# Transformer trunk: gated linear recurrence, differential attention and two MLPs

A Trainium2 kernel in Tile, and a series of changes to it. Each change is traced through the code, then its result is given.

The kernel takes one sequence of 512 tokens and width 1024 through a gated linear recurrence, an MLP, differential attention and a second MLP. Activations and weights are split into high and low float32r parts, and `mm3` sums three products of them in PSUM. Four PSUM banks of tag `mm` serve the projections and four of tag `sm` serve mostly the smaller products; `cp` and `wp` stay allocated throughout, while `hg`, `mlp0`, `at` and `mlp1` are opened one after another. `Plan` interleaves generators by an estimated TensorE clock and by `done` and `until` keys, which fixes the order of the TensorE instructions. Waits between engines and the release of slots follow from the tiles that each instruction reads and writes.

## The inputs

The reference program's inputs, by name, type and shape:

~~~text
x: float32 [1, 512, 1024]
a_norm_pre: float32 [1, 1024]
a_norm_post: float32 [1, 1024]
a_w_in: float32 [1, 1024, 4096]
a_lb: float32 [1, 1024]
a_gate_norm: float32 [1, 128]
a_w_out: float32 [1, 1024, 1024]
kv_norm: float32 [1024]
w_kv: float32 [1024, 2048]
b_norm_pre: float32 [1, 1024]
b_norm_post: float32 [1, 1024]
b_w_q: float32 [1, 1024, 1024]
b_lambda: float32 [1, 4, 64]
b_subln: float32 [1, 128]
b_w_out: float32 [1, 1024, 1024]
rel_bias: float32 [32, 16]
mlp_norm_pre: float32 [2, 1024]
mlp_norm_post: float32 [2, 1024]
mlp_w_up: float32 [2, 1024, 4096]
mlp_w_down: float32 [2, 4096, 1024]
~~~

## The kernel

This version passes the check below.

~~~python
import math
from contextlib import ExitStack
from itertools import chain
import concourse.bass as bass
import concourse.tile as tile
from concourse import mybir
from concourse._compat import with_exitstack
F32 = mybir.dt.float32
F32R = mybir.dt.float32r
I32 = mybir.dt.int32
U8 = mybir.dt.uint8
AF = mybir.ActivationFunctionType
ALU = mybir.AluOpType
AX = mybir.AxisListType
P = 128
D = 1024
S = 512
NH = 8
DFF = 4096
EPS = 1e-6
LAM_INIT = 0.8 - 0.6 * math.exp(-0.3 * 1)
LEVELS = (1, 2, 4, 8, 16, 32, 64)
NB = 640
NMM = 4
CHAIN_AHEAD = 300
G_APRE, G_APOST, G_KV, G_BPRE, G_BPOST = 0, 8, 16, 24, 32
G_MPRE, G_MPOST = (40, 48), (56, 64)
G_LB, G_GATE, G_SUB = 72, 80, 81
G_N = 82
class Plan:
    def __init__(self, tc):
        self.tc, self.t, self.chains, self.done = tc, 0.0, [], set()
    def spawn(self, gen, delay=0.0):
        self.chains.append([self.t + delay, None, gen])
    def until(self, *keys):
        return lambda: all(k in self.done for k in keys)
    def _step(self, c):
        try:
            r = next(c[2])
        except StopIteration:
            return False
        c[0], c[1] = (self.t, r) if callable(r) else (self.t + (r or 0.0), None)
        return True
    def run(self, main):
        m = [0.0, None, main]
        while m or self.chains:
            for c in self.chains:
                if c[0] <= self.t and (c[1] is None or c[1]()):
                    with self.tc.high_priority(offset=CHAIN_AHEAD):
                        if not self._step(c):
                            self.chains.remove(c)
                    break
            else:
                if m and m[0] <= self.t and (m[1] is None or m[1]()):
                    if not self._step(m):
                        m = None
                else:
                    ahead = [c[0] for c in self.chains + ([m] if m else []) if c[0] > self.t]
                    if not ahead:
                        raise RuntimeError("nothing can go on")
                    self.t = min(ahead)
@with_exitstack
def trunk_kernel(ctx: ExitStack, tc: tile.TileContext, x_t, w_qf, w_g, w_i, w_ao, w_k, w_q, w_v, w_bo, w_up, w_dn,
                 gains, lam_p, rel, onehot, ident_d, mask_d, out_t):
    nc = tc.nc
    PSUM = bass.MemoryType.PSUM
    cp = ctx.enter_context(tc.tile_pool(name="cp", bufs=1))
    wp = ctx.enter_context(tc.tile_pool(name="wp", bufs=1))
    pm = ctx.enter_context(tc.tile_pool(name="pm", bufs=1, space=PSUM))
    dr = ctx.enter_context(tc.tile_pool(name="dr", bufs=1, space=bass.MemoryType.DRAM))
    def mmt(name):
        return pm.tile([P, 512], F32, tag="mm", name=name, bufs=NMM)
    def smt(name):
        return pm.tile([P, 512], F32, tag="mm" if NMM == 8 else "sm", name=name, bufs=NMM if NMM == 8 else 8 - NMM)
    v, a, g = nc.vector, nc.scalar, nc.gpsimd
    plan = Plan(tc)
    done, until, spawn = plan.done.add, plan.until, plan.spawn
    class pe:
        @staticmethod
        def matmul(out, lhsT, rhs, **kw):
            n, m = rhs.free_size(), lhsT.free_size()
            load = 0.107 * m / P
            plan.t += 0.0025 + (max(n / 2400, load) if lhsT.dtype == F32R else max(4 * n / 2400, 2 * load))
            nc.tensor.matmul(out, lhsT, rhs, **kw)
        @staticmethod
        def transpose(out, in_, identity):
            plan.t += 0.109
            nc.tensor.transpose(out, in_, identity)
    xhi = [cp.tile([P, 2, S], F32R, name=f"xhi{i}") for i in range(4)]
    xlo = [cp.tile([P, 2, S], F32R, name=f"xlo{i}") for i in range(4)]
    uhi = [cp.tile([P, 2, S], F32R, name=f"uhi{i}") for i in range(4)]
    ulo = [cp.tile([P, 2, S], F32R, name=f"ulo{i}") for i in range(4)]
    gn = cp.tile([P, G_N], F32, name="gn")
    a.dma_start(gn, gains)
    ident = cp.tile([P, P], F32, name="ident")
    a.dma_start(ident, ident_d)
    mask = cp.tile([P, len(LEVELS), 64], U8, name="mask")
    with tc.tile_pool(name="mk", bufs=1) as mk:
        maskf = mk.tile([P, len(LEVELS), 64], F32, name="maskf")
        a.dma_start(maskf, mask_d)
        v.tensor_copy(mask, maskf)
    onesd = cp.tile([P, P], F32, name="onesd")
    v.memset(onesd, 1.0 / D)
    onesh = cp.tile([P, P], F32, name="onesh")
    v.memset(onesh, 1.0 / P)
    ones1 = cp.tile([P, P], F32, name="ones1")
    v.memset(ones1, 1.0)
    lb = cp.tile([P, NH], F32, name="lb")
    oml = cp.tile([P, NH], F32, name="oml")
    rb = cp.tile([P, S], F32, name="rb")
    rcol = cp.tile([P, 4], F32, name="rcol")
    ea = cp.tile([P, 4], F32, name="ea")
    nlam = cp.tile([P, 1], F32, name="nlam")
    subg = cp.tile([P, 1], F32, name="subg")
    bias_dr = dr.tile([16, P, NB], F32, name="bias_dr")
    def load_w(src, ncols, gain, name):
        out = []
        per = 1024 // ncols
        for pr in range(8 // per):
            raw = wp.tile([P, per, ncols], F32, tag="raw", name=f"raw_{name}_{pr}", bufs=4)
            nc.sync.dma_start(raw, src[:, per * pr:per * (pr + 1), :])
            hi = wp.tile([P, per, ncols], F32R, tag="whi", name=f"whi_{name}_{pr}", bufs=8)
            lo = wp.tile([P, per, ncols], F32R, tag="wlo", name=f"wlo_{name}_{pr}", bufs=8)
            if gain is None:
                a.activation(hi, raw, AF.Copy)
                v.tensor_tensor(lo, raw, hi.bitcast(F32), op=ALU.subtract)
            elif gain.shape[1] == 1:
                a.activation(hi, raw, AF.Copy, scale=gain)
                v.scalar_tensor_tensor(lo, raw, gain, hi.bitcast(F32), op0=ALU.mult, op1=ALU.subtract)
            else:
                for j in range(per):
                    gc = gain[:, per * pr + j:per * pr + j + 1]
                    a.activation(hi[:, j, :], raw[:, j, :], AF.Copy, scale=gc)
                    v.scalar_tensor_tensor(lo[:, j, :], raw[:, j, :], gc, hi[:, j, :].bitcast(F32),
                                           op0=ALU.mult, op1=ALU.subtract)
            out += [(hi[:, j, :], lo[:, j, :]) for j in range(per)]
        return out
    def mm3(ps, lh, ll, rh, rl, start, stop, sk=False):
        pe.matmul(ps, lh, rh, start=start, stop=False, skip_group_check=sk)
        pe.matmul(ps, lh, rl, start=False, stop=False, skip_group_check=sk)
        pe.matmul(ps, ll, rh, start=False, stop=stop, skip_group_check=sk)
    def wmm(ps, wt, kt, c0, xh, xl, lo, hi, start, stop, sk=False):
        wh, wl = wt[kt]
        j = kt % 2
        mm3(ps, wh[:, c0:c0 + P], wl[:, c0:c0 + P], xh[kt // 2][:, j, lo:hi], xl[kt // 2][:, j, lo:hi], start, stop, sk)
    def xmm(ps, wt, kt, ncols, t0, start, stop):
        wh, wl = wt[kt]
        j = kt % 2
        mm3(ps, xhi[kt // 2][:, j, t0:t0 + P], xlo[kt // 2][:, j, t0:t0 + P], wh[:, :ncols], wl[:, :ncols], start, stop)
    def rsqrt_col(ms, add, out, scale=1.0):
        n = ms.shape[1]
        x = cp.tile([P, 4], F32, tag="nx", name="nx", bufs=4)[:, :n]
        t = cp.tile([P, 4], F32, tag="nt", name="nt", bufs=4)[:, :n]
        if isinstance(add, float):
            v.tensor_scalar(x, ms, scale, add, op0=ALU.mult, op1=ALU.add)
        else:
            v.scalar_tensor_tensor(x, ms, scale, add, op0=ALU.mult, op1=ALU.add)
        v.tensor_scalar(out.bitcast(I32), x.bitcast(I32), -0.5, 1597463007.0, op0=ALU.mult, op1=ALU.add)
        for _ in range(3):
            v.scalar_tensor_tensor(t, out, -0.5, out, op0=ALU.mult, op1=ALU.mult)
            v.tensor_tensor(t, t, x, op=ALU.mult)
            v.scalar_tensor_tensor(out, t, 1.5, out, op0=ALU.add, op1=ALU.mult)
    def mean_cols(parts, n, ones):
        ps = smt("ps_mc")[:, :n // P]
        for t in range(n // P):
            for i, sq in enumerate(parts):
                pe.matmul(ps[:, t:t + 1], sq[:, t * P:(t + 1) * P], ones[:, 0:1], start=(i == 0), stop=(i == len(parts) - 1))
        return ps
    def diag(y, n, eng):
        dg = cp.tile([P, S], F32, tag="dg", name="dg", bufs=2)[:, :n]
        nt = n // P
        eng.tensor_tensor(dg.rearrange("p (t q) -> p t q", t=nt), ident.unsqueeze(1).to_broadcast([P, nt, P]),
                          y.unsqueeze(2).to_broadcast([P, nt, P]), op=ALU.mult)
        return dg
    def spread(dg, n):
        ps = smt("ps_sp")[:, :n]
        pe.matmul(ps, ones1, dg, start=True, stop=True)
        return ps
    def col(name):
        return cp.tile([P, 4], F32, tag="ny", name=name, bufs=6)
    halves = ((0, 256), (256, 512))
    def bounds(pool, ps_list, zacc, h, gpost, eab, want, name):
        lo, hi = halves[h]
        n = hi - lo
        c0, c1 = lo // P, hi // P
        def tl(tag, nm, bufs):
            return pool.tile([P, 2, n], F32, tag=tag, name=f"{nm}_{name}{h}", bufs=bufs)
        xhs = [xhi[pr][:, :, lo:hi] for pr in range(4)]
        xls = [xlo[pr][:, :, lo:hi] for pr in range(4)]
        hs = []
        for pr in range(4):
            r = tl("hs", f"hs{pr}", 4)
            g.tensor_tensor(r, xhs[pr].bitcast(F32), xls[pr].bitcast(F32), op=ALU.add)
            hs.append(r)
        def sums(srcs, nm):
            acc = tl("ssum", f"ss{nm}", 2)
            for pr in range(4):
                if pr == 0:
                    a.activation(acc, srcs(pr), AF.Square)
                else:
                    sq = tl("sq", f"sq{nm}{pr}", 2)
                    a.activation(sq, srcs(pr), AF.Square)
                    (v if pr == 3 else g).tensor_tensor(acc, acc, sq, op=ALU.add)
            return [acc[:, j, :] for j in range(2)]
        if zacc is not None:
            zs = [z[:, :, lo:hi] for z in zacc]
            def src(pr):
                v.tensor_tensor(zs[pr], ps_list[pr], zs[pr], op=ALU.add)
                return zs[pr]
        else:
            zs = [tl("z", f"z{pr}", 4) for pr in range(4)]
            def src(pr):
                a.activation(zs[pr], ps_list[pr], AF.Copy)
                return zs[pr]
        y = col("y")[:, :n // P]
        parts = sums(src, "p")
        yield 3.5
        ms = mean_cols(parts, n, onesd)
        rsqrt_col(ms, EPS if eab is None else eab[:, c0:c1], y)
        dg = diag(y, n, v)
        yield 3.2
        s = spread(dg, n)
        def new(pr):
            t = zs[pr]
            for j in range(2):
                kt = 2 * pr + j
                v.scalar_tensor_tensor(t[:, j, :], zs[pr][:, j, :], gn[:, gpost + kt:gpost + kt + 1], s,
                                       op0=ALU.mult, op1=ALU.mult)
            (g if want == "out" and pr % 2 == 1 else v).tensor_tensor(t, t, hs[pr], op=ALU.add)
            if want == "out":
                nc.sync.dma_start(out_t.rearrange("(k p) t -> p k t", p=P)[:, 2 * pr:2 * pr + 2, lo:hi], t)
                return
            a.activation(xhs[pr], t, AF.Copy)
            v.tensor_tensor(xls[pr], t, xhs[pr].bitcast(F32), op=ALU.subtract)
            return t
        if want == "out":
            for pr in range(4):
                new(pr)
            done(("out", h))
            return
        parts = sums(new, "n")
        yield 3.5
        done(("x", name, h))
        yield 6.0
        ms = mean_cols(parts, n, onesd)
        if want == "ea":
            v.tensor_scalar(ea[:, c0:c1], ms, EPS, math.sqrt(EPS), op0=ALU.add, op1=ALU.mult)
            v.tensor_tensor(ea[:, c0:c1], ea[:, c0:c1], ea[:, c0:c1], op=ALU.mult)
        else:
            rsqrt_col(ms, EPS, rcol[:, c0:c1])
            dg = diag(rcol[:, c0:c1], n, v)
            yield 3.2
            a.activation(rb[:, lo:hi], spread(dg, n), AF.Copy)
        done(("r", name, h))
    def by_halves(wt, xh, xl, name, before_last=()):
        for h, (lo, hi) in enumerate(halves):
            banks = [mmt(f"{name}_h{h}_{i}") for i in range(4)]
            views = [b.rearrange("p (j t) -> p j t", j=2) for b in banks]
            if h == 0:
                for kt in range(8):
                    if kt in dict(before_last):
                        yield dict(before_last)[kt]
                    for n in range(8):
                        wmm(views[n // 2][:, n % 2, :], wt[n // 4], kt, (n % 4) * P, xh, xl, lo, hi,
                            kt == 0 and n % 2 == 0, kt == 7, True)
                        yield 0
            else:
                for n in range(8):
                    for kt in range(8):
                        wmm(views[n // 2][:, n % 2, :], wt[n // 4], kt, (n % 4) * P, xh, xl, lo, hi, kt == 0, kt == 7)
                        yield 0
            yield views
    def out_proj(wsrc, gain, name, before_last):
        wt = [load_w(wsrc[i], 512, gain, f"{name}{i}") for i in range(2)]
        return by_halves(wt, uhi, ulo, name, before_last)
    def block(pool, proj, gpost, name, layer, want):
        h = 0
        pend = None
        for r in proj:
            if isinstance(r, list):
                spawn(bounds(pool, r, None, h, gpost, None, "ea", name), 0.3)
                h += 1
            else:
                yield r
        zacc = [pool.tile([P, 2, S], F32, name=f"zacc{layer}_{i}") for i in range(4)]
        def split_u(psv, uv_h, uv_l, n):
            shp = [P] + list(psv.shape[1:])
            r = pool.tile(shp, F32, tag="r", name=n, bufs=3)
            a.activation(r, psv, AF.Relu)
            v.tensor_tensor(r, r, r, op=ALU.mult)
            a.activation(uv_h, r, AF.Copy)
            v.tensor_tensor(uv_l, r, uv_h.bitcast(F32), op=ALU.subtract)
        gpre = gn[:, G_MPRE[layer]:G_MPRE[layer] + 8]
        for q in range(4):
            if q == 0:
                wt = [load_w(w_up[layer, i], 512, gpre, f"up{layer}_{i}") for i in range(2)]
                for h, (lo, hi) in enumerate(halves):
                    yield until(("x", name, h))
                    for pr in range(4):
                        ps = mmt(f"up{layer}_{h}_{pr}").rearrange("p (j t) -> p j t", j=2)
                        for j in range(2):
                            n = 2 * pr + j
                            for kt in range(8):
                                wmm(ps[:, j, :], wt[n // 4], kt, (n % 4) * P, xhi, xlo, lo, hi, kt == 0, kt == 7)
                                yield 0
                        split_u(ps, uhi[pr][:, :, lo:hi], ulo[pr][:, :, lo:hi], f"r{layer}_{h}_{pr}")
            else:
                for i in range(2):
                    wt = load_w(w_up[layer, 2 * q + i], 512, gpre, f"up{layer}_{2 * q + i}")
                    for n4 in range(4):
                        n = 4 * i + n4
                        ps = mmt(f"up{layer}_{q}_{n}")
                        for kt in range(8):
                            wmm(ps, wt, kt, n4 * P, xhi, xlo, 0, S, kt == 0, kt == 7)
                            yield 0
                        split_u(ps, uhi[n // 2][:, n % 2, :], ulo[n // 2][:, n % 2, :], f"r{layer}_{q}_{n}")
            if q < 3:
                for i in range(2):
                    wt = load_w(w_dn[layer, q, i], 512, None, f"dn{layer}_{q}_{i}")
                    pss = [mmt(f"dn{layer}_{q}_{i}_{n4}") for n4 in range(4)]
                    if i == 0:
                        order = [(kt, n4) for kt in range(8) for n4 in range(4)]
                    else:
                        order = [(kt, n4) for n4 in range(4) for kt in range(8)]
                    for kt, n4 in order:
                        wmm(pss[n4], wt, kt, n4 * P, uhi, ulo, 0, S, kt == 0, kt == 7)
                        if kt == 7:
                            n = 4 * i + n4
                            z = zacc[n // 2][:, n % 2, :]
                            if q == 0:
                                v.tensor_copy(z, pss[n4])
                            else:
                                v.tensor_tensor(z, pss[n4], z, op=ALU.add)
                        yield 0
            else:
                wt = [load_w(w_dn[layer, q, i], 512, None, f"dn{layer}_{q}_{i}") for i in range(2)]
                h = 0
                for r in by_halves(wt, uhi, ulo, f"dn{layer}"):
                    if isinstance(r, list):
                        spawn(bounds(pool, r, zacc, h, G_MPOST[layer], ea, want, f"m{layer}"), 0.3)
                        h += 1
                    else:
                        yield r
    def head_norm(pool, po, add, name):
        os = pool.tile([P, 4, P], F32, tag="os", name=f"os_{name}", bufs=2)
        ss = col("ss")
        for c in range(4):
            a.activation(os[:, c, :], po[:, c * P:(c + 1) * P], AF.Square, accum_out=ss[:, c:c + 1])
        y = col("yh")
        rsqrt_col(ss, add, y, 1.0 / P)
        for c in range(4):
            if c % 2 == 0:
                v.tensor_scalar(os[:, c, :], po[:, c * P:(c + 1) * P], y[:, c:c + 1], None, op0=ALU.mult)
            else:
                a.activation(os[:, c, :], po[:, c * P:(c + 1) * P], AF.Copy, scale=y[:, c:c + 1])
        yield 7.0
        pt = smt(f"hn_{name}")
        for c in range(4):
            pe.transpose(pt[:, c * P:(c + 1) * P], os[:, c, :], ident)
        yield pt
    def store_u(h, src):
        oh = uhi[h // 2][:, h % 2, :]
        a.activation(oh, src, AF.Copy)
        v.tensor_tensor(ulo[h // 2][:, h % 2, :], src, oh.bitcast(F32), op=ALU.subtract)
    def load_x(pr, hp, ssum):
        raw = wp.tile([P, 2, S], F32, tag="raw", name=f"raw_x{pr}", bufs=4)
        nc.sync.dma_start(raw, x_t.rearrange("(k p) t -> p k t", p=P)[:, 2 * pr:2 * pr + 2, :])
        a.activation(xhi[pr], raw, AF.Copy)
        v.tensor_tensor(xlo[pr], raw, xhi[pr].bitcast(F32), op=ALU.subtract)
        if pr == 0:
            a.activation(ssum, raw, AF.Square)
        else:
            sq = hp.tile([P, 2, S], F32, tag="vt", name=f"sqx{pr}", bufs=2)
            a.activation(sq, raw, AF.Square)
            v.tensor_tensor(ssum, ssum, sq, op=ALU.add)
    def start(ssum):
        lbe = cp.tile([P, NH], F32, name="lbe")
        lbz = cp.tile([P, NH], F32, name="lbz")
        alb = gn[:, G_LB:G_LB + NH]
        v.tensor_tensor(lbe, alb, alb, op=ALU.subtract)
        a.activation(lbe, lbe, AF.Exp)
        v.reciprocal(lbz, lbe)
        v.tensor_tensor(lbe, lbe, lbz, op=ALU.mult)
        v.tensor_tensor(lb, lbe, lbe, op=ALU.subtract)
        v.tensor_scalar(oml, lb, -1.0, 1.0, op0=ALU.mult, op1=ALU.add)
        yield 20.0
        rsqrt_col(mean_cols([ssum[:, j, :] for j in range(2)], S, onesd), EPS, rcol)
        dg = diag(rcol, S, v)
        yield 4.0
        a.activation(rb, spread(dg, S), AF.Copy)
        done("rb")
    def params(hp):
        lp = hp.tile([1, 256], F32, name="lp")
        a.dma_start(lp, lam_p)
        lpv = lp.rearrange("p (a b d) -> p a b d", a=2, b=2)
        pr_ = hp.tile([1, 2, 64], F32, name="lpr")
        v.tensor_tensor(pr_, lpv[:, :, 0, :], lpv[:, :, 1, :], op=ALU.mult)
        l2 = hp.tile([1, 2], F32, name="l2")
        v.tensor_reduce(l2, pr_, axis=AX.X, op=ALU.add)
        a.activation(l2, l2, AF.Exp)
        l1 = hp.tile([1, 1], F32, name="l1")
        v.tensor_tensor(l1, l2[:, 0:1], l2[:, 1:2], op=ALU.subtract)
        v.tensor_scalar(l1, l1, LAM_INIT, -1.0, op0=ALU.add, op1=ALU.mult)
        onesr = hp.tile([1, P], F32, name="onesr")
        v.memset(onesr, 1.0)
        yield 40.0
        psl = smt("psl")
        pe.matmul(psl[:, 0:1], onesr, l1, start=True, stop=True)
        v.tensor_copy(nlam, psl[:, 0:1])
        v.tensor_scalar(subg, gn[:, G_SUB:G_SUB + 1], 1.0 - LAM_INIT, None, op0=ALU.mult)
        relt = hp.tile([32, 16], F32, name="relt")
        a.dma_start(relt, rel)
        oht = hp.tile([32, NB], F32, name="oht")
        a.dma_start(oht, onehot)
        bw = hp.tile([16, NB], F32, name="bw")
        for c0, c1 in ((0, 512), (512, NB)):
            psb = smt(f"psb{c0}")
            pe.matmul(psb[:16, :c1 - c0], relt, oht[:, c0:c1], start=True, stop=True)
            v.tensor_copy(bw[:, c0:c1], psb[:16, :c1 - c0])
        nc.gpsimd.dma_start(bias_dr, bw.unsqueeze(1).to_broadcast([16, P, NB]))
        done("par")
    def hgrn(hp, w0):
        apre = gn[:, G_APRE:G_APRE + 8]
        def gate(ps, tag, name):
            z = hp.tile([P, S], F32, tag=tag, name=f"{tag}_{name}", bufs=4 if tag == "g" else 2)
            e = hp.tile([P, S], F32, tag="ek" if tag == "k" else "e", name=f"e{tag}_{name}", bufs=2 if tag == "k" else 1)
            v.tensor_tensor(z, ps, rb, op=ALU.mult)
            a.activation(e, z, AF.Sigmoid)
            return z, e
        def head(h, pss):
            kk, tf = gate(pss[1], "k", h)
            a.activation(kk, kk, AF.Sigmoid, scale=-1.0)
            v.tensor_scalar(tf, tf, oml[:, h:h + 1], lb[:, h:h + 1], op0=ALU.mult, op1=ALU.add)
            qq, sg = gate(pss[0], "q", h)
            v.scalar_tensor_tensor(qq, qq, oml[:, h:h + 1], sg, op0=ALU.mult, op1=ALU.mult)
            yield 4.5
            if h >= 2:
                yield until(("mix", h - 2))
            sc = hp.tile([P, 4, S], F32, tag="sc", name=f"sc{h}", bufs=2)
            ps0 = smt(f"g0_{h}")
            for c in range(4):
                pe.matmul(ps0[:, c * P:(c + 1) * P], kk[:, c * P:(c + 1) * P], qq[:, c * P:(c + 1) * P],
                          start=True, stop=True)
            yield 0
            v.tensor_tensor(sc[:, :, 0:P], ps0.rearrange("p (c t) -> p c t", c=4),
                            ident.unsqueeze(1).to_broadcast([P, 4, P]), op=ALU.mult)
            v.tensor_tensor(qq, qq, tf, op=ALU.mult)
            yield 1.0
            tt_ = hp.tile([P, S], F32, tag="tt", name=f"tt{h}", bufs=2)
            tcur = tf
            toff = 0
            for li, s in enumerate(LEVELS + (128, 256)):
                nb = S // (2 * s)
                qv = qq.rearrange("p (b two s) -> p b two s", two=2, s=s)
                kv = kk.rearrange("p (b two s) -> p b two s", two=2, s=s)
                if s <= 64:
                    b = P // (2 * s)
                    ps = smt(f"gl_{h}_{s}")
                    for c in range(4):
                        pe.matmul(ps[:, c * 64:(c + 1) * 64], kk[:, c * P:(c + 1) * P], qv[:, c * b:(c + 1) * b, 1, :],
                                  start=True, stop=True)
                    v.copy_predicated(
                        sc[:, :, 0:P].rearrange("p c (b two s) -> p c b two s", two=2, s=s)[:, :, :, 1, :],
                        mask[:, li, :].rearrange("p (b s) -> p b s", s=s).unsqueeze(1).to_broadcast([P, 4, b, s]),
                        ps[:, 0:256].rearrange("p (c b s) -> p c b s", c=4, s=s))
                elif s == 128:
                    ps = smt(f"gl_{h}_{s}")
                    for i, c in enumerate((0, 2)):
                        pe.matmul(ps[:, i * P:(i + 1) * P], kk[:, c * P:(c + 1) * P], qq[:, (c + 1) * P:(c + 2) * P],
                                  start=True, stop=True)
                    a.activation(sc[:, 0:4:2, P:2 * P], ps[:, 0:256].rearrange("p (c t) -> p c t", c=2), AF.Copy)
                else:
                    ps = smt(f"gl_{h}_{s}")
                    for c in range(2):
                        pe.matmul(ps[:, c * 256:(c + 1) * 256], kk[:, c * P:(c + 1) * P], qq[:, 256:512],
                                  start=True, stop=True)
                    a.activation(sc[:, 0, 256:512], ps[:, 0:256], AF.Copy)
                    a.activation(sc[:, 1, 128:384], ps[:, 256:512], AF.Copy)
                    break
                tv = tcur.rearrange("p (b two) -> p b two", two=2)
                v.tensor_tensor(qv[:, :, 1, :], qv[:, :, 1, :], tv[:, :, 0:1].to_broadcast([P, nb, s]), op=ALU.mult)
                v.tensor_tensor(kv[:, :, 0, :], kv[:, :, 0, :], tv[:, :, 1:2].to_broadcast([P, nb, s]), op=ALU.mult)
                tnew = tt_[:, toff:toff + nb]
                toff += nb
                if s < 128:
                    g.tensor_tensor(tnew, tv[:, :, 0], tv[:, :, 1], op=ALU.mult)
                tcur = tnew
                yield 1.7
            done(("rec", h))
            yield until(("g", h // 2))
            vt, gg = vts[h // 2], ggs[h]
            po = smt(f"o{h}")
            hc = (h % 2) * P
            for c in range(4):
                for c2 in range(c + 1):
                    pe.matmul(po[:, c * P:(c + 1) * P], sc[:, c2, (c - c2) * P:(c - c2 + 1) * P], vt[:, c2, hc:hc + P],
                              start=(c2 == 0), stop=(c2 == c))
                yield 0
            for pt in head_norm(hp, po, EPS, f"a{h}"):
                if isinstance(pt, float):
                    yield pt
            v.tensor_tensor(gg, pt, gg, op=ALU.mult)
            store_u(h, gg)
            yield 2.5
            done(("mix", h))
        vts, ggs = {}, {}
        for p in range(4):
            for h in (2 * p, 2 * p + 1):
                if h >= 2:
                    yield until(("rec", h - 2))
                wt = w0 if h == 0 else load_w(w_qf[h], 256, apre, f"qf{h}")
                pss = [mmt(f"qf{h}_{n}") for n in range(2)]
                if h == 0:
                    yield 6.0
                    for kt in range(8):
                        for n in (1, 0):
                            wmm(pss[n], wt, kt, n * P, xhi, xlo, 0, S, kt == 0, kt == 7)
                        yield 0.3
                    yield until("rb")
                else:
                    for n in (1, 0):
                        for kt in range(8):
                            wmm(pss[n], wt, kt, n * P, xhi, xlo, 0, S, kt == 0, kt == 7)
                            yield 0
                spawn(head(h, pss))
            if p >= 2:
                yield until(("mix", 2 * p - 4), ("mix", 2 * p - 3))
            wv = load_w(w_i[p], 256, apre, f"wi{p}")
            vt = vts[p] = hp.tile([P, 4, 256], F32, tag="vt", name=f"vt{p}", bufs=2)
            for t2 in range(2):
                ps = mmt(f"i{p}_{t2}").rearrange("p (j t) -> p j t", j=2)
                yield from values(ps, wv, t2)
                keep_values(vt, ps, t2)
            wt = load_w(w_g[p], 256, apre, f"wg{p}")
            for j in range(2):
                ps = mmt(f"g{p}_{j}")
                for kt in range(8):
                    wmm(ps, wt, kt, j * P, xhi, xlo, 0, S, kt == 0, kt == 7)
                    yield 0
                gg, sg = gate(ps, "g", 2 * p + j)
                v.tensor_tensor(gg, gg, sg, op=ALU.mult)
                ggs[2 * p + j] = gg
            done(("g", p))
    def values(ps, wv, t2):
        for j in range(2):
            for kt in range(8):
                xmm(ps[:, j, :], wv, kt, 256, (2 * t2 + j) * P, kt == 0, kt == 7)
                yield 0
    def keep_values(vt, ps, t2):
        for j in range(2):
            tt = 2 * t2 + j
            a.activation(vt[:, tt, :], ps[:, j, :], AF.Copy, scale=rcol[:, tt:tt + 1])
    def attention_first(f):
        wk = load_w(w_k[0], 256, gn[:, G_KV:G_KV + 8], "wk0")
        wq = load_w(w_q[0], 256, gn[:, G_BPRE:G_BPRE + 8], "wq0")
        f["wv"] = load_w(w_v[0], 256, gn[:, G_KV:G_KV + 8], "wv0")
        f["pss"] = [mmt(f"kq0_{j}") for j in range(3)] + [smt("kq0_3")]
        f["pv"] = mmt("v0_0").rearrange("p (j t) -> p j t", j=2)
        for t2, (lo, hi) in enumerate(halves):
            yield until(("x", "m0", t2))
            for i in range(4):
                for kt in range(8):
                    wmm(f["pss"][i][:, lo:hi], (wk, wq)[i // 2], kt, (i % 2) * P, xhi, xlo, lo, hi, kt == 0, kt == 7)
                    yield 0
            if t2 == 0:
                yield from values(f["pv"], f["wv"], 0)
        yield until(("r", "m0", 0), ("r", "m0", 1))
    def attention(ap, f):
        def keep(t, nm, ps):
            if nm == "k":
                v.tensor_tensor(t, ps, rb, op=ALU.mult)
            else:
                v.scalar_tensor_tensor(t, ps, 0.125, rb, op0=ALU.mult, op1=ALU.mult)
        def unit(h, qi, kt_, qt_, vt, bt, po, mx):
            hc = (h % 2) * P
            nk = P * (qi + 1)
            m_ = mx[:, qi, :]
            n = 4 * h + qi
            if n >= 3:
                yield until(("att", n - 3))
            if n >= 1:
                yield until(("att_a", n - 1))
            lg = []
            for m in range(2):
                ps = smt(f"lg{h}_{qi}_{m}")
                pe.matmul(ps[:, :nk], qt_[64 * m:64 * m + 64, qi * P:(qi + 1) * P],
                          kt_[64 * m:64 * m + 64, :nk], start=True, stop=True)
                l = ap.tile([P, S], F32, tag=f"lg{m}", name=f"l{h}_{qi}_{m}", bufs=3)
                v.tensor_tensor_reduce(l[:, :nk], ps[:, :nk], bt[:, m, 384 - P * qi:384 - P * qi + nk],
                                       1.0, -3e38, op0=ALU.add, op1=ALU.max, accum_out=m_[:, m:m + 1])
                v.tensor_scalar(m_[:, m:m + 1], m_[:, m:m + 1], -1.0, None, op0=ALU.mult)
                a.activation(l[:, :nk], l[:, :nk], AF.Exp, bias=m_[:, m:m + 1], accum_out=m_[:, 2 + m:3 + m])
                lg.append(l)
            v.reciprocal(m_[:, 4:5], m_[:, 3:4])
            v.scalar_tensor_tensor(m_[:, 5:6], m_[:, 2:3], nlam, m_[:, 4:5], op0=ALU.mult, op1=ALU.mult)
            v.scalar_tensor_tensor(lg[0][:, :nk], lg[1][:, :nk], m_[:, 5:6], lg[0][:, :nk], op0=ALU.mult, op1=ALU.add)
            yield 1.0
            done(("att_a", n))
            yield 3.5 + 0.9 * qi
            pt = smt(f"pt{h}_{qi}")
            for kc in range(qi + 1):
                pe.transpose(pt[:, kc * P:(kc + 1) * P], lg[0][:, kc * P:(kc + 1) * P], ident)
            at = ap.tile([P, S], F32, tag="at", name=f"at{h}_{qi}", bufs=2)
            a.activation(at[:, :nk], pt[:, :nk], AF.Copy)
            yield 1.5 + 0.2 * qi
            yield until(("v", h // 2))
            for kc in range(qi + 1):
                pe.matmul(po[:, qi * P:(qi + 1) * P], at[:, kc * P:(kc + 1) * P], vt[:, kc, hc:hc + P],
                          start=(kc == 0), stop=(kc == qi))
            done(("att", n))
            if qi == 3:
                ez = col("ez")
                v.scalar_tensor_tensor(ez, mx[:, :, 2], EPS, mx[:, :, 2], op0=ALU.mult, op1=ALU.mult)
                for hn in head_norm(ap, po, ez, f"b{h}"):
                    if isinstance(hn, float):
                        yield hn
                store_u(h, hn)
                yield 2.0
                done(("amix", h))
        def attend(h, kt_, qt_, vt):
            bt = ap.tile([P, 2, S], F32, tag="bt", name=f"bt{h}", bufs=2)
            src = bass.AP(bias_dr.tensor, bias_dr.offset + 2 * h * P * NB + 127, [[NB - 1, P], [P * NB, 2], [1, S]])
            nc.sync.dma_start(bt, src)
            g.memset(bt[0:64, :, 448:512], -1e30)
            po = smt(f"ao{h}")
            mx = ap.tile([P, 4, 8], F32, tag="mx", name=f"mx{h}", bufs=4)
            for qi in range(4):
                spawn(unit(h, qi, kt_, qt_, vt, bt, po, mx), 1.5)
        for hq in range(4):
            vt = ap.tile([P, 4, 256], F32, tag="vt", name=f"av{hq}", bufs=2)
            if hq == 0:
                pss = f["pss"]
                wv = f["wv"]
                keep_values(vt, f["pv"], 0)
            else:
                wk = load_w(w_k[hq], 256, gn[:, G_KV:G_KV + 8], f"wk{hq}")
                wq = load_w(w_q[hq], 256, gn[:, G_BPRE:G_BPRE + 8], f"wq{hq}")
                pss = [None] * 4
            ts = []
            for i in (0, 2, 1, 3):
                nm = "kq"[i // 2]
                if hq > 0:
                    if i < 2 and hq > 1:
                        yield until(("amix", 2 * hq - 4 + i % 2))
                    pss[i] = mmt(f"kq{hq}_{i}")
                    for kt in range(8):
                        wmm(pss[i], (wk, wq)[i // 2], kt, (i % 2) * P, xhi, xlo, 0, S, kt == 0, kt == 7)
                        yield 0
                t = ap.tile([P, S], F32, tag=nm, name=f"{nm}t{hq}_{i % 2}", bufs=4)
                keep(t, nm, pss[i])
                ts.append(t)
                if len(ts) % 2 == 0:
                    attend(2 * hq + i % 2, ts[-2], ts[-1], vt)
            if hq > 0:
                wv = load_w(w_v[hq], 256, gn[:, G_KV:G_KV + 8], f"wv{hq}")
            for t2 in range(1 if hq == 0 else 0, 2):
                ps = mmt(f"v{hq}_{t2}").rearrange("p (j t) -> p j t", j=2)
                yield from values(ps, wv, t2)
                keep_values(vt, ps, t2)
            done(("v", hq))
    def main():
        with tc.tile_pool(name="hg", bufs=1) as hp:
            ssum = hp.tile([P, 2, S], F32, tag="sc", name="ss_x", bufs=2)
            load_x(0, hp, ssum)
            w0 = load_w(w_qf[0], 256, gn[:, G_APRE:G_APRE + 8], "qf0")
            for pr in range(1, 4):
                load_x(pr, hp, ssum)
            spawn(start(ssum))
            yield from hgrn(hp, w0)
            proj = out_proj(w_ao, gn[:, G_GATE:G_GATE + 1], "ao",
                            ((6, until(("mix", 6))), (7, until(("mix", 7)))))
            for r in proj:
                if isinstance(r, list):
                    break
                yield r
        with tc.tile_pool(name="mlp0", bufs=1, reuse_waits="tile") as mp:
            spawn(params(mp), 60.0)
            yield from block(mp, chain([r], proj), G_APOST, "ao", 0, "r")
            first = {}
            yield from attention_first(first)
            yield until("par")
        with tc.tile_pool(name="at", bufs=1, reuse_waits="tile") as ap:
            yield from attention(ap, first)
            proj = out_proj(w_bo, subg, "bo", ((6, until(("amix", 6))), (7, until(("amix", 7)))))
            for r in proj:
                if isinstance(r, list):
                    break
                yield r
        with tc.tile_pool(name="mlp1", bufs=1, reuse_waits="tile") as mp:
            yield from block(mp, chain([r], proj), G_BPOST, "bo", 1, "out")
            yield until(("out", 0), ("out", 1))
    with tc.manual_schedule(engines={mybir.EngineType.PE}):
        plan.run(main())
def _bucket_onehot(np):
    half, exact, far = 16, 8, 128
    relpos = np.arange(NB) - 511
    n = np.abs(relpos)
    nf = np.maximum(n, 1).astype(np.float32)
    large = exact + (np.log(nf / np.float32(exact)) / np.float32(math.log(far / exact)) * np.float32(half - exact)).astype(np.int32)
    b = np.where(relpos > 0, half, 0) + np.where(n < exact, n, np.minimum(large, half - 1))
    oh = np.zeros((32, NB), np.float32)
    oh[b, np.arange(NB)] = 1.0
    return oh
def _layout(i):
    import numpy as np
    i = {k: np.asarray(w) for k, w in i.items()}
    def blocks(w, ncols):
        k, n = w.shape
        return np.ascontiguousarray(w.reshape(k // P, P, n // ncols, ncols).transpose(2, 1, 0, 3))
    win = i["a_w_in"][0]
    qf = np.stack([win[:, c:c + D].reshape(D, NH, P) for c in (0, D)], axis=2)
    cols = lambda w: w.reshape(-1, P).T
    up, dn = i["mlp_w_up"], i["mlp_w_down"]
    li = np.arange(64)
    mask = np.zeros((P, len(LEVELS), 64), np.float32)
    for n, s in enumerate(LEVELS):
        t = (li // s) * 2 * s + s + li % s
        k = np.arange(P)[:, None]
        mask[:, n, :] = ((k // (2 * s)) == (t // (2 * s))) & ((k // s) % 2 == 0)
    gains = np.concatenate([cols(w) for w in (
        i["a_norm_pre"][0], i["a_norm_post"][0], i["kv_norm"], i["b_norm_pre"][0], i["b_norm_post"][0],
        i["mlp_norm_pre"][0], i["mlp_norm_pre"][1], i["mlp_norm_post"][0], i["mlp_norm_post"][1],
        i["a_lb"][0], i["a_gate_norm"][0], i["b_subln"][0])], axis=1)
    return {
        "x_t": np.ascontiguousarray(i["x"][0].T),
        "w_qf": blocks(qf.reshape(D, NH * 2 * P), 256),
        "w_g": blocks(win[:, 3 * D:4 * D], 256),
        "w_i": blocks(win[:, 2 * D:3 * D], 256),
        "w_ao": blocks(i["a_w_out"][0], 512),
        "w_k": blocks(i["w_kv"][:, :D], 256),
        "w_q": blocks(i["b_w_q"][0], 256),
        "w_v": blocks(i["w_kv"][:, D:], 256),
        "w_bo": blocks(i["b_w_out"][0], 512),
        "w_up": np.stack([blocks(up[n], 512) for n in range(2)]),
        "w_dn": np.stack([np.stack([blocks(dn[n, q * D:(q + 1) * D], 512) for q in range(4)]) for n in range(2)]),
        "gains": np.ascontiguousarray(gains),
        "lam_p": np.ascontiguousarray(i["b_lambda"].reshape(1, 256)),
        "rel": np.ascontiguousarray(i["rel_bias"]),
        "onehot": _bucket_onehot(np),
        "ident": np.eye(P, dtype=np.float32),
        "mask": mask,
    }
def kernel(**inputs):
    import numpy as _np
    import concourse.bacc as _bacc
    import concourse.tile as _tile
    from concourse import mybir as _mybir
    from concourse.bass_utils import run_bass_kernel_spmd as _run
    arrays = {f"in_{k}_dram": w for k, w in _layout(inputs).items()}
    nc = _bacc.Bacc("TRN2", target_bir_lowering=False, num_devices=1)
    args = [nc.dram_tensor(n, w.shape, _mybir.dt.from_np(w.dtype), kind="ExternalInput").ap() for n, w in arrays.items()]
    args.append(nc.dram_tensor("out_0_dram", (D, S), _mybir.dt.float32, kind="ExternalOutput").ap())
    with _tile.TileContext(nc) as tc:
        trunk_kernel(tc, *args)
    r = _run(nc, [arrays], core_ids=[0])
    return _np.ascontiguousarray(r.results[0]["out_0_dram"].T).reshape(1, S, D)
~~~

## The check

Each version is built for the chip and then run in the instruction-level simulator with its race detector on. The run must end, and the outputs must be finite and agree with the reference within bounds. A version can fail by a data race (a PSUM bank conflict among them), a semaphore race, a deadlock, NaN or inf, wrong values, a read of memory that it has not written, or a refusal by the build. The simulator fills memory that was never written with NaN and refuses most reads of bytes that still belong to an earlier tile. Tile gives a tile its slot at its first write; tiles of one tag take their slots in the order in which the code first writes them, while other ready work may be reordered; a deadlock over slots is found when the kernel is built.

## Change 1, to the kernel above

~~~diff
--- before.py
+++ after.py
@@ -430,10 +430,11 @@
         def head(h, pss):
             kk, tf = gate(pss[1], "k", h)
             a.activation(kk, kk, AF.Sigmoid, scale=-1.0)
-            v.tensor_scalar(tf, tf, oml[:, h:h + 1], lb[:, h:h + 1], op0=ALU.mult, op1=ALU.add)
+            g.tensor_scalar(kk, kk, oml[:, h:h + 1], None, op0=ALU.mult)
+            g.tensor_scalar(tf, tf, oml[:, h:h + 1], lb[:, h:h + 1], op0=ALU.mult, op1=ALU.add)
             qq, sg = gate(pss[0], "q", h)
-            v.scalar_tensor_tensor(qq, qq, oml[:, h:h + 1], sg, op0=ALU.mult, op1=ALU.mult)
-            yield 4.5
+            v.tensor_tensor(qq, qq, sg, op=ALU.mult)
+            yield 4.0
             if h >= 2:
                 yield until(("mix", h - 2))
             sc = hp.tile([P, 4, S], F32, tag="sc", name=f"sc{h}", bufs=2)
@@ -479,7 +480,7 @@
                     break
                 tv = tcur.rearrange("p (b two) -> p b two", two=2)
                 v.tensor_tensor(qv[:, :, 1, :], qv[:, :, 1, :], tv[:, :, 0:1].to_broadcast([P, nb, s]), op=ALU.mult)
-                v.tensor_tensor(kv[:, :, 0, :], kv[:, :, 0, :], tv[:, :, 1:2].to_broadcast([P, nb, s]), op=ALU.mult)
+                g.tensor_tensor(kv[:, :, 0, :], kv[:, :, 0, :], tv[:, :, 1:2].to_broadcast([P, nb, s]), op=ALU.mult)
                 tnew = tt_[:, toff:toff + nb]
                 toff += nb
                 if s < 128:
@@ -508,14 +509,13 @@
             for h in (2 * p, 2 * p + 1):
                 if h >= 2:
                     yield until(("rec", h - 2))
-                wt = w0 if h == 0 else load_w(w_qf[h], 256, apre, f"qf{h}")
+                wt = load_w(w_qf[h], 256, apre, f"qf{h}")
                 pss = [mmt(f"qf{h}_{n}") for n in range(2)]
                 if h == 0:
-                    yield 6.0
                     for kt in range(8):
                         for n in (1, 0):
                             wmm(pss[n], wt, kt, n * P, xhi, xlo, 0, S, kt == 0, kt == 7)
-                        yield 0.3
+                        yield 0
                     yield until("rb")
                 else:
                     for n in (1, 0):
@@ -596,13 +596,13 @@
             v.scalar_tensor_tensor(lg[0][:, :nk], lg[1][:, :nk], m_[:, 5:6], lg[0][:, :nk], op0=ALU.mult, op1=ALU.add)
             yield 1.0
             done(("att_a", n))
-            yield 3.5 + 0.9 * qi
+            yield 2.5 + 0.9 * qi
             pt = smt(f"pt{h}_{qi}")
             for kc in range(qi + 1):
                 pe.transpose(pt[:, kc * P:(kc + 1) * P], lg[0][:, kc * P:(kc + 1) * P], ident)
-            at = ap.tile([P, S], F32, tag="at", name=f"at{h}_{qi}", bufs=2)
+            at = ap.tile([P, S], F32, tag="at", name=f"at{h}_{qi}", bufs=3)
             a.activation(at[:, :nk], pt[:, :nk], AF.Copy)
-            yield 1.5 + 0.2 * qi
+            yield 1.0 + 0.1 * qi
             yield until(("v", h // 2))
             for kc in range(qi + 1):
                 pe.matmul(po[:, qi * P:(qi + 1) * P], at[:, kc * P:(kc + 1) * P], vt[:, kc, hc:hc + P],
@@ -623,7 +623,7 @@
             nc.sync.dma_start(bt, src)
             g.memset(bt[0:64, :, 448:512], -1e30)
             po = smt(f"ao{h}")
-            mx = ap.tile([P, 4, 8], F32, tag="mx", name=f"mx{h}", bufs=4)
+            mx = ap.tile([P, 4, 8], F32, tag="mx", name=f"mx{h}", bufs=2)
             for qi in range(4):
                 spawn(unit(h, qi, kt_, qt_, vt, bt, po, mx), 1.5)
         for hq in range(4):
@@ -640,8 +640,8 @@
             for i in (0, 2, 1, 3):
                 nm = "kq"[i // 2]
                 if hq > 0:
-                    if i < 2 and hq > 1:
-                        yield until(("amix", 2 * hq - 4 + i % 2))
+                    if i < 3:
+                        yield until(("amix", 2 * hq - 2 + i % 2))
                     pss[i] = mmt(f"kq{hq}_{i}")
                     for kt in range(8):
                         wmm(pss[i], (wk, wq)[i // 2], kt, (i % 2) * P, xhi, xlo, 0, S, kt == 0, kt == 7)
~~~

The change moves the `oml` factor from `qq` to `kk`, shifts work to GpSimd, reloads head 0's weights, retimes PE work, resizes `mx` and `at`, and moves the `amix` waits. Two things are to be checked: whether `oml` enters each score product exactly once, and whether the new `amix` waits can all be met and cover reuse of two `mx` slots.

In `head`, `g.tensor_scalar(kk, kk, oml[:, h:h + 1], None, op0=ALU.mult)` scales `kk`, and `qq` is now multiplied by `sg` alone. Every score matmul contracts a slice of `kk` with a slice of `qq` over the partitions, and `oml` has one value per partition. The level loop multiplies both only by `tf` and its products. Each score product holds `oml` once.

For `hq > 0`, i = 0 and 2 wait for `amix` 2hq-2 and i = 1 for 2hq-1. Those units were spawned in pass hq-1. They need earlier units and the `"v"` key that the main generator sets as it ends that pass, so the waits are met. Two `mx` slots hold heads 2hq-2 and 2hq-1. The last read of `mx`, for `ez`, precedes `amix`, and each new `attend` follows the wait for the head whose slot it takes.

The `at` pool takes 54.25 KiB beside 80 in `wp` and about 73.5 in `cp`, inside the 208 KiB that the Trainium skill ("SBUF — State Buffer") gives as usable.

Verdict: it passes the check.

Result: the version passed the check.

## Change 2, to the kernel above

~~~diff
--- before.py
+++ after.py
@@ -208,9 +208,8 @@
                 v.tensor_tensor(zs[pr], ps_list[pr], zs[pr], op=ALU.add)
                 return zs[pr]
         else:
-            zs = [tl("z", f"z{pr}", 4) for pr in range(4)]
+            zs = ps_list
             def src(pr):
-                a.activation(zs[pr], ps_list[pr], AF.Copy)
                 return zs[pr]
         y = col("y")[:, :n // P]
         parts = sums(src, "p")
@@ -220,8 +219,12 @@
         dg = diag(y, n, v)
         yield 3.2
         s = spread(dg, n)
+        if zacc is None:
+            s_ = pool.tile([P, n], F32, tag="s", name=f"s_{name}{h}", bufs=1)
+            a.activation(s_, s, AF.Copy)
+            s = s_
         def new(pr):
-            t = zs[pr]
+            t = zs[pr] if zacc is not None else tl("t", f"t{pr}", 2)
             for j in range(2):
                 kt = 2 * pr + j
                 v.scalar_tensor_tensor(t[:, j, :], zs[pr][:, j, :], gn[:, gpost + kt:gpost + kt + 1], s,
~~~

When `zacc` is None, `bounds` now reads the projection directly from `ps_list`, copies `s` into `s_`, and writes results to new `t` tiles. Two things are to be checked: whether the `mm` banks of the first half are released without needing PE work queued behind the second half's matmuls, and whether each `scalar_tensor_tensor` takes at most one tensor input from PSUM.

`by_halves` takes four banks with `mmt` per half, and tag `mm` has `NMM` = 4 slots. `block` spawns `bounds` on the first half with a delay of 0.3 and goes straight on to the second half. The first matmul into `ao_h1_0` thus stands in TensorE's order ahead of `mean_cols`, which follows `yield 3.5`, and of `spread`, which follows `yield 3.2`.

With `zs = ps_list`, the last reader of each bank `ao_h0_0` to `ao_h0_3` is `v.scalar_tensor_tensor` in `new`. It needs `s_`, copied from the `spread` matmul, which needs `dg`, `y` and the `mean_cols` matmuls. Matmuls start in program order, as the Trainium skill ("PSUM — Partial Sum Buffer") states. So the matmul into `ao_h1_0` waits for one of four held slots, the slot for `new`, `new` for `spread`, and `spread` for the matmul ahead of it.

In `new`, `zs[pr]` lies in PSUM, `s_` in SBUF, and the gain is a `[P, 1]` scalar: one PSUM tensor. The circle over `mm` still closes with no slot freed.

Verdict: it deadlocks.

Result: the version deadlocked.

~~~text
DeadlockException: Deadlock detected!
Tile whi_up0_0_0_3243 (needed by I-3245, InstActivation from kernel.py::133) is waiting for a slot of tag 'whi' of pool 'wp' (bufs=8); all of that tag's slots are held by whi_ao0_0_2623, whi_ao0_1_2629, whi_ao0_2_2635, whi_ao0_3_2641, whi_ao1_0_2647, whi_ao1_1_2653, whi_ao1_2_2659, whi_ao1_3_2665.
Tile raw_up0_1_0_3273 (needed by I-3274, InstDMACopy from kernel.py::121) is waiting for a slot of tag 'raw' of pool 'wp' (bufs=4); all of that tag's slots are held by raw_up0_0_0_3241, raw_up0_0_1_3249, raw_up0_0_2_3257, raw_up0_0_3_3265.
Tile hs0_ao1_3309 (needed by I-3310, InstTensorTensor from kernel.py::193) is waiting for a slot of tag 'hs' of pool 'mlp0' (bufs=4); all of that tag's slots are held by hs0_ao0_2962, hs1_ao0_2964, hs2_ao0_2966, hs3_ao0_2968.
[cut]
~~~

## Change 3, on top of change 1

~~~diff
--- before.py
+++ after.py
@@ -80,7 +80,7 @@
         def matmul(out, lhsT, rhs, **kw):
             n, m = rhs.free_size(), lhsT.free_size()
             load = 0.107 * m / P
-            plan.t += 0.0025 + (max(n / 2400, load) if lhsT.dtype == F32R else max(4 * n / 2400, 2 * load))
+            plan.t += max(n / 2400, load) if lhsT.dtype == F32R else max(4 * n / 2400, 2 * load)
             nc.tensor.matmul(out, lhsT, rhs, **kw)
         @staticmethod
         def transpose(out, in_, identity):
@@ -220,8 +220,12 @@
         dg = diag(y, n, v)
         yield 3.2
         s = spread(dg, n)
+        if zacc is None:
+            s_ = pool.tile([P, n], F32, tag="s", name=f"s_{name}{h}", bufs=1)
+            a.activation(s_, s, AF.Copy)
+            s = s_
         def new(pr):
-            t = zs[pr]
+            t = zs[pr] if zacc is not None else tl("t", f"t{pr}", 2)
             for j in range(2):
                 kt = 2 * pr + j
                 v.scalar_tensor_tensor(t[:, j, :], zs[pr][:, j, :], gn[:, gpost + kt:gpost + kt + 1], s,
@@ -353,7 +357,7 @@
                 v.tensor_scalar(os[:, c, :], po[:, c * P:(c + 1) * P], y[:, c:c + 1], None, op0=ALU.mult)
             else:
                 a.activation(os[:, c, :], po[:, c * P:(c + 1) * P], AF.Copy, scale=y[:, c:c + 1])
-        yield 7.0
+        yield 5.5
         pt = smt(f"hn_{name}")
         for c in range(4):
             pe.transpose(pt[:, c * P:(c + 1) * P], os[:, c, :], ident)
@@ -368,11 +372,11 @@
         a.activation(xhi[pr], raw, AF.Copy)
         v.tensor_tensor(xlo[pr], raw, xhi[pr].bitcast(F32), op=ALU.subtract)
         if pr == 0:
-            a.activation(ssum, raw, AF.Square)
+            g.tensor_tensor(ssum, raw, raw, op=ALU.mult)
         else:
             sq = hp.tile([P, 2, S], F32, tag="vt", name=f"sqx{pr}", bufs=2)
-            a.activation(sq, raw, AF.Square)
-            v.tensor_tensor(ssum, ssum, sq, op=ALU.add)
+            g.tensor_tensor(sq, raw, raw, op=ALU.mult)
+            g.tensor_tensor(ssum, ssum, sq, op=ALU.add)
     def start(ssum):
         lbe = cp.tile([P, NH], F32, name="lbe")
         lbz = cp.tile([P, NH], F32, name="lbz")
@@ -383,7 +387,7 @@
         v.tensor_tensor(lbe, lbe, lbz, op=ALU.mult)
         v.tensor_tensor(lb, lbe, lbe, op=ALU.subtract)
         v.tensor_scalar(oml, lb, -1.0, 1.0, op0=ALU.mult, op1=ALU.add)
-        yield 20.0
+        yield 6.0
         rsqrt_col(mean_cols([ssum[:, j, :] for j in range(2)], S, onesd), EPS, rcol)
         dg = diag(rcol, S, v)
         yield 4.0
@@ -509,7 +513,7 @@
             for h in (2 * p, 2 * p + 1):
                 if h >= 2:
                     yield until(("rec", h - 2))
-                wt = load_w(w_qf[h], 256, apre, f"qf{h}")
+                wt = w0 if h == 0 else load_w(w_qf[h], 256, apre, f"qf{h}")
                 pss = [mmt(f"qf{h}_{n}") for n in range(2)]
                 if h == 0:
                     for kt in range(8):
@@ -646,7 +650,7 @@
                     for kt in range(8):
                         wmm(pss[i], (wk, wq)[i // 2], kt, (i % 2) * P, xhi, xlo, 0, S, kt == 0, kt == 7)
                         yield 0
-                t = ap.tile([P, S], F32, tag=nm, name=f"{nm}t{hq}_{i % 2}", bufs=4)
+                t = ap.tile([P, S], F32, tag=nm, name=f"{nm}t{hq}_{i % 2}", bufs=2)
                 keep(t, nm, pss[i])
                 ts.append(t)
                 if len(ts) % 2 == 0:
~~~

The change adds `s_` and `t` tiles to `bounds`, moves the input squares to GpSimd, reuses `w0`, shortens planned delays, and halves the `k` and `q` buffers. Two things are to be checked: whether `mlp0` with its added tiles fits in SBUF beside `cp` and `wp`, and whether the `amix` waits order the last reads of `kt_` and `qt_` before their slots are rewritten.

Per partition, `mlp0` holds four `hs`, two `ssum`, two `sq`, four `z` and three `r` tiles of 2 KiB and four `zacc` tiles of 4 KiB, 46 KiB together. `params(mp)` puts `lp`, `lpr`, `onesr`, `oht`, `bw` and smaller tiles in the same pool, over 7 KiB. The `z` tiles stay, `s_` adds 1 KiB and two `t` tiles add 4, so the pool needs over 58 KiB.

`wp` takes 16 KiB for `raw` and 32 each for `whi` and `wlo`: 80. In `cp`, sixteen activation tiles take 64 KiB, `dg` 4, `rb` 2, and `ident` with three ones matrices 2: 72 before the small tiles. Of the 208 KiB usable by the Trainium skill ("SBUF — State Buffer"), at most 56 remain.

Units of one head run their `lg` matmuls in turn, all before `amix`. Passes with `hq > 0` wait for `amix` 2hq-2 before i = 0 and 2, and for 2hq-1 before i = 1, with i = 3 behind it. The `k` and `q` slots are ordered, but `mlp0` cannot be placed.

Verdict: the build refuses it.

Result: the version was refused by the build.

~~~text
ValueError: Not enough space for pool "mlp0" with 58.125 kb per partition, max_allocated=0 in MemoryType.SB. There was 54.375 kb per partition left
  Pool allocated at kernel.py:680
  line 758, in kernel: trunk_kernel(tc, *args)
~~~

## Change 4, on top of change 1

~~~diff
--- before.py
+++ after.py
@@ -80,7 +80,7 @@
         def matmul(out, lhsT, rhs, **kw):
             n, m = rhs.free_size(), lhsT.free_size()
             load = 0.107 * m / P
-            plan.t += 0.0025 + (max(n / 2400, load) if lhsT.dtype == F32R else max(4 * n / 2400, 2 * load))
+            plan.t += max(n / 2400, load) if lhsT.dtype == F32R else max(4 * n / 2400, 2 * load)
             nc.tensor.matmul(out, lhsT, rhs, **kw)
         @staticmethod
         def transpose(out, in_, identity):
@@ -353,7 +353,7 @@
                 v.tensor_scalar(os[:, c, :], po[:, c * P:(c + 1) * P], y[:, c:c + 1], None, op0=ALU.mult)
             else:
                 a.activation(os[:, c, :], po[:, c * P:(c + 1) * P], AF.Copy, scale=y[:, c:c + 1])
-        yield 7.0
+        yield 5.5
         pt = smt(f"hn_{name}")
         for c in range(4):
             pe.transpose(pt[:, c * P:(c + 1) * P], os[:, c, :], ident)
@@ -368,11 +368,11 @@
         a.activation(xhi[pr], raw, AF.Copy)
         v.tensor_tensor(xlo[pr], raw, xhi[pr].bitcast(F32), op=ALU.subtract)
         if pr == 0:
-            a.activation(ssum, raw, AF.Square)
+            g.tensor_tensor(ssum, raw, raw, op=ALU.mult)
         else:
             sq = hp.tile([P, 2, S], F32, tag="vt", name=f"sqx{pr}", bufs=2)
-            a.activation(sq, raw, AF.Square)
-            v.tensor_tensor(ssum, ssum, sq, op=ALU.add)
+            g.tensor_tensor(sq, raw, raw, op=ALU.mult)
+            g.tensor_tensor(ssum, ssum, sq, op=ALU.add)
     def start(ssum):
         lbe = cp.tile([P, NH], F32, name="lbe")
         lbz = cp.tile([P, NH], F32, name="lbz")
@@ -383,7 +383,7 @@
         v.tensor_tensor(lbe, lbe, lbz, op=ALU.mult)
         v.tensor_tensor(lb, lbe, lbe, op=ALU.subtract)
         v.tensor_scalar(oml, lb, -1.0, 1.0, op0=ALU.mult, op1=ALU.add)
-        yield 20.0
+        yield 6.0
         rsqrt_col(mean_cols([ssum[:, j, :] for j in range(2)], S, onesd), EPS, rcol)
         dg = diag(rcol, S, v)
         yield 4.0
@@ -509,7 +509,7 @@
             for h in (2 * p, 2 * p + 1):
                 if h >= 2:
                     yield until(("rec", h - 2))
-                wt = load_w(w_qf[h], 256, apre, f"qf{h}")
+                wt = w0 if h == 0 else load_w(w_qf[h], 256, apre, f"qf{h}")
                 pss = [mmt(f"qf{h}_{n}") for n in range(2)]
                 if h == 0:
                     for kt in range(8):
@@ -646,7 +646,7 @@
                     for kt in range(8):
                         wmm(pss[i], (wk, wq)[i // 2], kt, (i % 2) * P, xhi, xlo, 0, S, kt == 0, kt == 7)
                         yield 0
-                t = ap.tile([P, S], F32, tag=nm, name=f"{nm}t{hq}_{i % 2}", bufs=4)
+                t = ap.tile([P, S], F32, tag=nm, name=f"{nm}t{hq}_{i % 2}", bufs=2)
                 keep(t, nm, pss[i])
                 ts.append(t)
                 if len(ts) % 2 == 0:
~~~

The change moves the input squares and their sum to GpSimd, reuses `w0` for head 0, shortens planned delays, and halves the `k` and `q` buffers. Two things are to be checked: whether `mean_cols` reads `ssum` only after all four GpSimd contributions, and whether the `amix` waits put the last PE reads of `kt_` and `qt_` before reuse of their slots.

`load_x` for pr = 0 writes `ssum` with `g.tensor_tensor(ssum, raw, raw, op=ALU.mult)`; for pr = 1, 2 and 3 it writes `sq` and adds it to `ssum`, also on GpSimd. `main` makes all four calls before `spawn(start(ssum))`, and `mean_cols` reads `ssum` inside `start` after `yield 6.0`. In code order the read follows one write and three adds on that tile, so TensorE waits for the fourth. The 6.0 sets the matmuls' place in TensorE's order, and the adds need nothing from TensorE, so no circle forms.

Tags `k` and `q` have two slots each, filled by heads 2hq-2 and 2hq-1 of the pass before. A head reads `kt_` and `qt_` only in the `lg` matmuls of its four units. Each unit waits for `att_a` of the one before, so unit 3 reads last, ahead of `done(("amix", h))`. The tiles for i = 0 and 2 come after `amix` 2hq-2; i = 1 waits for 2hq-1 and i = 3 follows it. Every `keep` that rewrites a slot therefore stands behind that slot's last TensorE read.

Verdict: it passes the check.

Result: the version passed the check.

## Change 5, to the kernel above

~~~diff
--- before.py
+++ after.py
@@ -353,7 +353,7 @@
                 v.tensor_scalar(os[:, c, :], po[:, c * P:(c + 1) * P], y[:, c:c + 1], None, op0=ALU.mult)
             else:
                 a.activation(os[:, c, :], po[:, c * P:(c + 1) * P], AF.Copy, scale=y[:, c:c + 1])
-        yield 7.0
+        yield 5.5
         pt = smt(f"hn_{name}")
         for c in range(4):
             pe.transpose(pt[:, c * P:(c + 1) * P], os[:, c, :], ident)
@@ -479,7 +479,7 @@
                     break
                 tv = tcur.rearrange("p (b two) -> p b two", two=2)
                 v.tensor_tensor(qv[:, :, 1, :], qv[:, :, 1, :], tv[:, :, 0:1].to_broadcast([P, nb, s]), op=ALU.mult)
-                v.tensor_tensor(kv[:, :, 0, :], kv[:, :, 0, :], tv[:, :, 1:2].to_broadcast([P, nb, s]), op=ALU.mult)
+                g.tensor_tensor(kv[:, :, 0, :], kv[:, :, 0, :], tv[:, :, 1:2].to_broadcast([P, nb, s]), op=ALU.mult)
                 tnew = tt_[:, toff:toff + nb]
                 toff += nb
                 if s < 128:
@@ -511,11 +511,10 @@
                 wt = w0 if h == 0 else load_w(w_qf[h], 256, apre, f"qf{h}")
                 pss = [mmt(f"qf{h}_{n}") for n in range(2)]
                 if h == 0:
-                    yield 6.0
                     for kt in range(8):
                         for n in (1, 0):
                             wmm(pss[n], wt, kt, n * P, xhi, xlo, 0, S, kt == 0, kt == 7)
-                        yield 0.3
+                        yield 0
                     yield until("rb")
                 else:
                     for n in (1, 0):
@@ -623,7 +622,7 @@
             nc.sync.dma_start(bt, src)
             g.memset(bt[0:64, :, 448:512], -1e30)
             po = smt(f"ao{h}")
-            mx = ap.tile([P, 4, 8], F32, tag="mx", name=f"mx{h}", bufs=4)
+            mx = ap.tile([P, 4, 8], F32, tag="mx", name=f"mx{h}", bufs=2)
             for qi in range(4):
                 spawn(unit(h, qi, kt_, qt_, vt, bt, po, mx), 1.5)
         for hq in range(4):
@@ -640,13 +639,13 @@
             for i in (0, 2, 1, 3):
                 nm = "kq"[i // 2]
                 if hq > 0:
-                    if i < 2 and hq > 1:
-                        yield until(("amix", 2 * hq - 4 + i % 2))
+                    if i < 3:
+                        yield until(("amix", 2 * hq - 2 + i % 2))
                     pss[i] = mmt(f"kq{hq}_{i}")
                     for kt in range(8):
                         wmm(pss[i], (wk, wq)[i // 2], kt, (i % 2) * P, xhi, xlo, 0, S, kt == 0, kt == 7)
                         yield 0
-                t = ap.tile([P, S], F32, tag=nm, name=f"{nm}t{hq}_{i % 2}", bufs=4)
+                t = ap.tile([P, S], F32, tag=nm, name=f"{nm}t{hq}_{i % 2}", bufs=2)
                 keep(t, nm, pss[i])
                 ts.append(t)
                 if len(ts) % 2 == 0:
~~~

The change moves the `kv` update to GpSimd, drops or shortens several planned delays, halves the `mx`, `k` and `q` buffers, and moves the `amix` waits. Two things are to be checked: whether each level's matmuls read `kk` only after the GpSimd update, and whether the `amix` waits can be met and precede every reuse of an `mx`, `k` or `q` slot.

Each level first runs its matmuls on `kk`, then, except the last, writes `kv[:, :, 0, :]`, a view of the same tile, with `g.tensor_tensor`. The next level follows `yield 1.7`. There are nine levels, s = 1 to 256, and the last breaks before the update, so eight updates lie between nine sets of reads. In code order each update comes after its own level's reads and before the next level's. Both dependences are on `kk`: GpSimd waits for TensorE, then TensorE waits for GpSimd.

For `hq > 0`, i = 0 and 2 wait for `amix` 2hq-2, i = 1 waits for 2hq-1, and i = 3 follows that. The units that set these keys need earlier units and `("v", h // 2)`, which the main generator sets as it ends pass hq-1, so it can wait without holding them back. Two slots of `mx`, `k` and `q` hold heads 2hq-2 and 2hq-1. The `lg` matmuls, the last readers of `k` and `q`, and the `ez` read of `mx` all stand before `amix`. Each new `keep` or `attend` stands behind the wait for the head it replaces.

Verdict: it passes the check.

Result: the version passed the check.

## Change 6, on top of change 4

~~~diff
--- before.py
+++ after.py
@@ -430,11 +430,10 @@
         def head(h, pss):
             kk, tf = gate(pss[1], "k", h)
             a.activation(kk, kk, AF.Sigmoid, scale=-1.0)
-            g.tensor_scalar(kk, kk, oml[:, h:h + 1], None, op0=ALU.mult)
-            g.tensor_scalar(tf, tf, oml[:, h:h + 1], lb[:, h:h + 1], op0=ALU.mult, op1=ALU.add)
+            v.tensor_scalar(tf, tf, oml[:, h:h + 1], lb[:, h:h + 1], op0=ALU.mult, op1=ALU.add)
             qq, sg = gate(pss[0], "q", h)
-            v.tensor_tensor(qq, qq, sg, op=ALU.mult)
-            yield 4.0
+            v.scalar_tensor_tensor(qq, qq, oml[:, h:h + 1], sg, op0=ALU.mult, op1=ALU.mult)
+            yield 4.5
             if h >= 2:
                 yield until(("mix", h - 2))
             sc = hp.tile([P, 4, S], F32, tag="sc", name=f"sc{h}", bufs=2)
~~~

The change returns the `oml` factor from `kk` to `qq`, moves the `tf` update from GpSimd to VectorE, and lengthens the delay after them to 4.5. Two things are to be checked: whether `oml` still enters each product of `kk` and `qq` exactly once, and whether `tf` is fully updated before the level loop reads it on VectorE and GpSimd.

`kk` now enters the level loop as the sigmoid of the negated gate, and `v.scalar_tensor_tensor(qq, qq, oml[:, h:h + 1], sg, op0=ALU.mult, op1=ALU.mult)` puts `oml` into `qq`. The score matmuls contract slices of `kk` and `qq` over the partitions, with one `oml` value per partition. Later updates multiply `qq` by `tf` and `tv`, and `kk` by `tv`; none brings in `oml` as a separate factor. Each product contains it once.

`gate` writes `tf` on ScalarE, and `v.tensor_scalar(tf, tf, ...)` rewrites it in place before `yield 4.5`. Its readers come later in the code: `v.tensor_tensor(qq, qq, tf, op=ALU.mult)`, and at s = 1, where `tcur` is `tf`, the VectorE update of `qv` and the GpSimd updates of `kv` and `tnew`. Each of them reads the tile that the VectorE instruction wrote, so each waits on that write's completion, GpSimd included. From s = 2 on, `tcur` is a slice of `tt_` and `tf` is read no more. The 4.5 changes when the plan resumes `head`, not the order of these accesses to `tf`.

Verdict: it passes the check.

Result: the version passed the check.
